# A change to a kernel

A Trainium2 kernel in raw Bass. Each change is traced through the code before it is run; then its result is given, and at the end why.

## The inputs

From the reference program:

~~~python
D_MODEL = 1024
BATCH = 1
SEQ = 1024
DEPTH = 1
DEC_BATCH = 1
DEC_SEQ = 64
PAST_LEN = 512
CHUNK = 64
EPS = 1e-6
SSD_HEADS = 8
SSD_HEAD_DIM = 64
SSD_INNER = SSD_HEADS * SSD_HEAD_DIM
SSD_GROUPS = 2
SSD_STATE = 64
CONV_W = 4
CONV_CH = SSD_INNER + 2 * SSD_GROUPS * SSD_STATE
FOX_HEADS = 4
FOX_HEAD_DIM = 64
FOX_INNER = FOX_HEADS * FOX_HEAD_DIM
FOX_BLOCK = 128
MLP_GROUPS = 4
MLP_GROUP_DIM = 64
MLP_INNER = MLP_GROUPS * MLP_GROUP_DIM
MLP_CHUNK = 128
D_MIX = SSD_INNER + FOX_INNER + MLP_INNER
PROJ_SIZES = (SSD_INNER, CONV_CH, SSD_HEADS, FOX_INNER, FOX_INNER, FOX_INNER, FOX_HEADS, MLP_INNER, MLP_INNER)
D_PROJ = SSD_INNER + CONV_CH + SSD_HEADS + 3 * FOX_INNER + FOX_HEADS + 2 * MLP_INNER
PEER_HEADS = 8
PEER_KEYS = 128
PEER_EXPERTS = PEER_KEYS * PEER_KEYS
PEER_D_KEY = 256
PEER_TOPK = 16
PEER_BLOCK = 256
kernel_name = "hymba_ssd_fox_chunkmlp_peer_stream_step"
~~~

The reference program's inputs, by name, type and shape:

~~~text
x_prompt: float32 [1, 1024, 1024]
x_sample: float32 [1, 64, 1024]
c_prompt: float32 [1, 1024]
c_sample: float32 [1, 1024]
cache_fox_k: float32 [1, 1, 512, 4, 64]
cache_fox_v: float32 [1, 1, 512, 4, 64]
cache_fox_logf: float32 [1, 1, 512, 4]
state_ssm: float32 [1, 1, 8, 64, 64]
state_conv: float32 [1, 1, 3, 768]
norm1_g: float32 [1, 1024]
norm2_g: float32 [1, 1024]
w_ada: float32 [1, 1024, 6144]
b_ada: float32 [1, 6144]
w_in: float32 [1, 1024, 2572]
conv_w: float32 [1, 4, 768]
conv_b: float32 [1, 768]
dt_bias: float32 [1, 8]
a_log: float32 [1, 8]
d_skip: float32 [1, 8]
ssd_norm_g: float32 [1, 512]
q_norm_g: float32 [1, 64]
k_norm_g: float32 [1, 64]
fgate_b: float32 [1, 4]
w_s: float32 [1, 4, 128, 128]
b_s: float32 [1, 4, 128]
w_out: float32 [1, 1024, 1024]
peer_wq: float32 [1, 1024, 2048]
peer_keys: float32 [1, 8, 2, 128, 128]
peer_u: float32 [1, 16384, 1024]
peer_v: float32 [1, 16384, 1024]
~~~

## The kernel

This version passes the check below. Parts that the changes do not touch are left out, as marked.

~~~python
from contextlib import ExitStack
import concourse.bass as bass
from concourse import mybir
F32 = mybir.dt.float32
U32 = mybir.dt.uint32
ALU = mybir.AluOpType
ACT = mybir.ActivationFunctionType
X = mybir.AxisListType.X
P = 128
DM = 1024
KD = DM // P
SEQ, TS, PAST = 1024, 64, 512
NT = SEQ // P
NPAST = PAST // P
EPS = 1e-6
H, HD, G, NS = 8, 64, 2, 64
SI = H * HD
NB = 6
FH, FD = 4, 64
CB = 6 * KD
GONE = -1e30
AUG = 97
PH, PK, TK = 8, 128, 16
NSLOT = PH * TK
RING = 8
BATCH = 2
C_XBC, C_Z, C_QK, C_UM, C_VFD = 0, 768, 1280, 1792, 2304
DPROJ = 2572
N_VFD = 268
S_BIAS, S_SIGN, S_ALOG, S_DSKIP, S_GSSD, S_GQ, S_GK, S_BS = 0, 12, 24, 32, 40, 552, 616, 680
class Chain:
    def __init__(self, eng, sem):
        self.eng, self.sem, self.base, self.n = eng, sem, 0, 0
    def __call__(self, ins):
        ins.then_inc(self.sem, 1)
        self.n += 1
        self.eng.wait_ge(self.sem, self.base + self.n)
    def loop(self, i, per, first):
        self.base, self.n = i * per + first, 0
class Steps:
    def __init__(self, eng, sem):
        self.eng, self.sem, self.n = eng, sem, 0
    def mark(self, ins):
        ins.then_inc(self.sem, 1)
        self.n += 1
    def after(self):
        self.eng.wait_ge(self.sem, self.n)
def prev(eng, sem, value):
    if not isinstance(value, int) or value > 0:
        eng.wait_ge(sem, value)
def build(nc, a, o):
    with ExitStack() as ctx:
        sems = {}
        def sb(name, shape, dt=F32):
            return ctx.enter_context(nc.sbuf_tensor(name, shape, dt))
        def sem(name):
            if name not in sems:
                sems[name] = ctx.enter_context(nc.semaphore(name))
            return sems[name]
        bank = [ctx.enter_context(nc.psum_tensor(f"bank{i}", [P, 512], F32)) for i in range(8)]
        xmid = nc.dram_tensor("xmid", [SEQ + P, DM], F32).ap()
        ident, ones, upto, after = (sb(n, [P, P]) for n in ("ident", "ones", "upto", "after"))
        maskq = sb("maskq", [P, P])
        small = sb("small", [P, 684])
        modc = sb("modc", [P, CB, 2])
        gain1, gain2 = sb("gain1", [P, KD, 2]), sb("gain2", [P, KD, 2])
# ... lines 67 to 71 left out
        N_KEYS = 2 * PH * PK
        shared = sb("shared", [P, KD * DPROJ])
        wqT = shared[:, 0:2 * PH * DM].rearrange("p (a n) -> p a n", n=DM)
        keysT = shared[:, 2 * PH * DM:2 * PH * DM + N_KEYS]
        PA = ExitStack()
        def sa(name, shape, dt=F32):
            return PA.enter_context(nc.sbuf_tensor(name, shape, dt))
        with PA:
# ... lines 80 to 101 left out
            E = sa("E", [P, H * P])
# ... lines 103 to 125 left out
            FIRST = lambda n: isinstance(n, int) and n == 0
            T_OF = lambda n: TS if FIRST(n) else P
            HIST = lambda n: n - 1 if n else NPAST
            HB = lambda n: (HIST(n) + 3) // 4
            HIST_BEFORE = lambda n: sum(FH * HB(m) for m in range(n))
            KEYS_BEFORE = lambda n: sum(FH * (HB(m) + 1) for m in range(n))
            KEY_BANK = lambda n, h, c: 5 + h % 3 if HB(n) == 0 else 6 - c if HB(n) == 1 else 5 + (c + 1) % 3
# ... lines 133 to 138 left out
                def ada(c):
                    sp.dma_start(wada[:, c % 2], wv[:, :, 512 * c:512 * c + 512]).then_inc(sem(f"ada_in{c % 2}"), 16)
# ... lines 141 to 196 left out
            def _(pool):
                pool.memset(silc[:, :, :], 0.0).then_inc(sem("silc_clear"), 1)
                for tile, value in ((ident, 0.0), (ones, 1.0), (upto, 1.0), (after, 1.0), (maskq, 0.0)):
                    pool.memset(tile[:, :], value).then_inc(pchain, 1)
                pool.wait_ge(pchain, 5)
                for tile, cmp, fill, step, chan in ((ident, ALU.not_equal, 1.0, -1, 1), (upto, ALU.is_ge, 0.0, 1, -1), (after, ALU.is_gt, 0.0, -1, 1),
                                                    (maskq, ALU.is_ge, GONE, -1, 1)):
                    last = pool.affine_select(out=tile[:, :], in_=tile[:, :], pattern=[[step, P]], compare_op=cmp, fill=fill, base=0, channel_multiplier=chan)
                last.then_inc(s_const, 1)
                pool.memset(vh[:, :, :, :], 0.0).then_inc(pchain, 1)
                pool.memset(st[:, :], 0.0).then_inc(sem("hist_clear"), 1)
                pool.wait_ge(pchain, 6)
                pool.memset(vh[:, :, :, FD:FD + 1], 1.0).then_inc(sem("hist_clear"), 1)
                pool.memset(ka[:, :, :], 0.0).then_inc(pchain, 1)
                pool.memset(qa[:, :, :], 0.0).then_inc(pchain, 1)
                pool.memset(vt[:, :, :], 1.0).then_inc(pchain, 1)
                pool.wait_ge(pchain, 9)
                pool.memset(ka[:, :, 96:97], 1.0).then_inc(pchain, 1)
                pool.memset(qa[:, :, 64:65], 1.0).then_inc(s_init, 1)
                pool.wait_ge(pchain, 10)
                pool.memset(segr[:, 0:8], 0.0).then_inc(s_init, 1)
                then = Chain(pool, sem("pool_steps"))
                mhalf = badac[:, 0:8]
                pool.wait_ge(s_mod, 1)
                then(pool.memset(mhalf, -0.5))
                def power(out, src, mean_of, made, n, done):
                    pool.wait_ge(sem(made), n + 1)
                    then(pool.tensor_scalar(out, src, 1.0 / mean_of, EPS, ALU.mult, ALU.add))
                    pool.tensor_tensor(out, out, mhalf[0:out.shape[0], 0:out.shape[1]], ALU.pow).then_inc(sem(done), 1)
                power(rstd[0:TS, :], ssum[0:TS, :], DM, "x_sq", 0, "rstd")
                for n in range(NT + 1):
                    T = T_OF(n)
                    power(qr[0:T, :], qs[0:T, :], FD, "qk_sum", n, "qk_rstd")
                    power(vr[0:T, :], var[0:T, :], 64, "v_var", n, "v_rstd")
                    if n < NT:
                        power(rstd[:, :], ssum[:, :], DM, "x_sq", n + 1, "rstd")
                    power(yr[0:T, :], ysum[0:T, :], SI, "y_sq", n, "y_rstd")
            @block.tensor
            def _(pe):
                def mod_turned(c):
                    if c == 0:
                        pe.wait_ge(sem("sel"), 1)
                    pe.wait_ge(sem("mod_row"), c + 1)
                    for b in range(4):
                        mm = pe.matmul(bank[2][:, 2 * (4 * c + b):2 * (4 * c + b) + 2], mod_row[c % 2][:, b * P:(b + 1) * P], sel[:, :], start=True, stop=True)
                    mm.then_inc(sem("mod_turned"), 1)
# ... lines 243 to 252 left out
                def turn(out, src, w):
                    return pe.transpose(out, src, ident[0:w, 0:w])
                def x_turned(n):
                    T = T_OF(n)
# ... lines 257 to 372 left out
                    def weigh(h):
                        pe.wait_ge(sem("pT_exp"), KEYS_BEFORE(n) + (HB(n) + 1) * (h + 1))
                        probs, own = ((pT, pT[:, 8, :]), (pT2, pown))[h % 2]
                        for j in range(HT):
                            pe.matmul(bank[2][0:T, h * 65:h * 65 + 65], probs[:, j, 0:T], vh[:, j, h, :], start=(j == 0), stop=False)
                        pe.matmul(bank[2][0:T, h * 65:h * 65 + 65], own[0:T, 0:T], vt[0:T, h, :], start=(HT == 0), stop=True).then_inc(sem("pv"), 1)
# ... lines 379 to 406 left out
            def _(act):
# ... lines 408 to 412 left out
                def x_gained(n):
                    T = T_OF(n)
# ... lines 415 to 506 left out
            def _(dve):
                then = Chain(dve, dchain)
                def bc(ap, shape):
                    return ap.broadcast_to(shape)
# ... lines 511 to 522 left out
                def x_scaled(n):
                    T = T_OF(n)
                    dve.wait_ge(sem("rstd"), n + 1)
                    dve.tensor_scalar(xn[0:T, :], xn[0:T, :], rstd[0:T, 0:1], None, ALU.mult).then_inc(sem("xn"), 1)
                def x_gained(n):
                    T = T_OF(n)
# ... lines 529 to 698 left out
        with ExitStack() as PB:
            def sp_(name, shape, dt=F32):
                return PB.enter_context(nc.sbuf_tensor(name, shape, dt))
# ... lines 702 to 710 left out
            mrow = [rows[:, 0, :], yout[:, :], rows[:, 1, :], xs[1][:, :], rows[:, 2, :], rows[:, 3, :]]
# ... lines 712 to 724 left out
            TB = lambda n: P if n else TS
            SLOTS = lambda n: NSLOT if n else NSLOT // 2
            BEFORE = lambda n: n * NSLOT - NSLOT // 2 if n else 0
            heads = lambda n: PH if n else PH // 2
            flat = lambda ap: ap.rearrange("p h k -> p (h k)")
            NSTAGE = NSLOT // BATCH
            AT_SQUARE, AT_H2, AT_SHIFT, AT_TURN, AT_TURNED = 6, 8, 9, 10, 11
            AT_S, AT_COPY = range(12, 44), (21, 29, 37, 45)
            SEARCH, PER_QUARTER = 22, 8
            AT_GK, AT_INDEX, AT_EXP, AT_GATES = 56, 56, 58, 59
            FOLDS = (0, 1, 2, 3, 8, 9, 10, 11, 4, 5, 6, 7, 12, 13, 14, 15)
            AFTER_TURN, AFTER_S = 9, (12, 15)
            QUARTER = lambda n, c: c if n else (0, 2, 1, 3)[c]
            S_BANK = lambda n, c: 2 + c if n else 4 + c % 2
            TURN_BANK = lambda n: 4 if n else 6
            SUM_BANK = lambda n: 0 if n % 2 else 6
            FINISH_AT = 3
            def row_source(i):
                r, k = divmod(i, KD)
                r = (1, 3, 0, 2, 4, 5)[r]
                return (gain2[:, k, r % 2:r % 2 + 1], modc[:, 24 + k, r % 2:r % 2 + 1], modc[:, 40 + k, r % 2:r % 2 + 1])[r // 2]
            def row_part_of(i):
                r, k = divmod(i, KD)
                return mrow[(1, 3, 0, 2, 4, 5)[r]][:, 512 * (k // 4):512 * (k // 4) + 512]
            def stages(n, j):
                m = NSTAGE * BATCH // SLOTS(n)
                return range(j * m, (j + 1) * m)
            @block.sync
            def _(sp):
                for half in (slice(0, TS), slice(TS, P)):
                    sp.dma_start(xs[0][half, :], xmid[SEQ:SEQ + TS, :]).then_inc(sem("xm_in"), 16)
                for n in range(NT + 1):
                    if n == 0:
                        sp.wait_ge(sem("h2"), 1)
                        sp.dma_start(xs[1][:, :], xmid[0:P, :]).then_inc(sem("xm_in"), 16)
                    sp.wait_ge(sem("y_ready"), n + 1)
                    if n + 2 <= NT:
                        sp.dma_start(xs[n % 2][:, :], xmid[(n + 1) * P:(n + 2) * P, :]).then_inc(sem("xm_in"), 16)
                    if n:
                        sp.dma_start(o["yp"][(n - 1) * P:n * P, :], yout[:, :]).then_inc(sem("y_stored"), 16)
                    else:
                        for c in range(2):
                            sp.dma_start(o["ys"][:, 512 * c:512 * c + 512], yout[TS * c:TS * c + TS, 512 * c:512 * c + 512]).then_inc(sem("y_stored"), 16)
                sp.wait_ge(sem("y_stored"), 16 * (NT + 2))
            @block.gpsimd
            def _(pool):
                pool.iota(iota[:, :], [[1, TK]], base=0, channel_multiplier=0, allow_small_or_imprecise_dtypes=True).then_inc(sem("iota"), 1)
                for n in range(NT + 1):
                    for k in range(SLOTS(n)):
                        if k == 0:
                            pool.wait_ge(sem("routed"), n + 1)
                            pool.sem_inc(sem("pool_fence"), 1)
                        pool.wait_ge(sem("slot_free"), BEFORE(n) + k + 1)
                        pool.sem_inc(sem("pool_fence"), 1)
                        pool.indirect_dma_start(ring[:, k % RING, :], None, a["uv"], bass.IndirectOffsetOnAxis(flat(eidxs[n % 2][:, :, :])[:, k:k + 1], 0)).then_inc(sem(f"landed{k % RING}"), 16)
            @block.tensor
            def _(pe):
                def row_part(i):
                    pe.wait_ge(sem("diag2"), i + 1)
                    if i >= 8:
                        pe.wait_ge(sem("row2_read"), i // 4 - 1)
                    pe.matmul(bank[6 + (i // 4) % 2][:, P * (i % 4):P * (i % 4) + P], ones[:, :], dg[:, i % 2, :], start=True, stop=True).then_inc(sem("row2"), 1)
                def front(n, stage):
                    if stage == AT_TURN:
                        pe.wait_ge(sem("h2"), n + 1)
                        prev(pe, sem("s_copied"), n * 4)
                        for k in range(KD):
                            mm = pe.transpose(bank[TURN_BANK(n) + k // 4][:, (k % 4) * P:(k % 4) * P + P], h2s[n % 2][:, k * P:(k + 1) * P], ident[:, :])
                        mm.then_inc(sem("h2T_mm"), 1)
                    if stage in AT_S:
                        c, k = divmod(AT_S.index(stage), KD)
                        if stage == AT_S[0]:
                            pe.wait_ge(sem("h2T"), n + 1)
                        if n == 0 and c >= 2 and k == 0:
                            pe.wait_ge(sem("s_copied"), c - 1)
                        q = QUARTER(n, c)
                        part = slice(0, P) if n else slice(TS * (c % 2), TS * (c % 2) + TS)
                        mm = pe.matmul(bank[S_BANK(n, c)][part, :], h2T[:, k, part], wk[:, k, 512 * q:512 * q + 512], start=(k == 0), stop=(k == KD - 1),
                                       tile_position=(0, part.start))
                        if k == KD - 1:
                            mm.then_inc(sem("s_mm"), 1)
                def peer(n, j):
                    T = TB(n)
                    if j == 0:
                        prev(pe, sem("sum_read"), n - 1)
                    for k in range(j * BATCH, (j + 1) * BATCH):
                        pe.wait_ge(sem("dg"), BEFORE(n) + k + 1)
                        for c in range(2):
                            at = 0 if n else TS * c
                            mm = pe.matmul(bank[SUM_BANK(n) + c][at:at + T, :], dg[:, k % RING, 0:T], ring[:, k % RING, DM + 512 * c:DM + 512 * c + 512],
                                           start=(k == 0), stop=(k == SLOTS(n) - 1), tile_position=(0, at))
                        mm.then_inc(sem("slot_free"), 1)
                pe.wait_ge(sem("keys_in"), 16)
                pe.wait_ge(sem("wq_in"), 16)
                for at, i in enumerate(FOLDS):
                    b = 2 * (at % 2)
                    if at >= 2:
                        pe.wait_ge(sem("folded"), at - 1)
                    for k in range(KD):
                        mm = pe.matmul(bank[b + k // 4][:, (k % 4) * P:(k % 4 + 1) * P], wqT[:, i, k * P:(k + 1) * P], cand[:, i * PK:(i + 1) * PK], start=True, stop=True)
                    mm.then_inc(sem("fold"), 1)
                    if at < KD:
                        row_part(2 * at)
                        row_part(2 * at + 1)
                    if at == AFTER_TURN:
                        front(0, AT_TURN)
                    for half in range(2):
                        if at == AFTER_S[half]:
                            pe.wait_ge(sem("folded"), 8 * half + 8)
                            for k in range(KD):
                                front(0, AT_S[KD * 2 * half + k])
                                front(0, AT_S[KD * (2 * half + 1) + k])
                for i in range(2 * KD, 6 * KD):
                    row_part(i)
                pe.wait_ge(sem("row2_read"), 12)
                pe.sem_inc(sem("slot_free"), RING)
# ... lines 841 to 847 left out
            def _(act):
                own = Steps(act, sem("act_steps"))
                def front(n, stage):
                    if stage == AT_SQUARE:
                        act.wait_ge(sem("xm_in"), 16 * n + 32)
                        if n >= 2:
                            act.wait_ge(sem("dots"), (BEFORE(n - 2) + SLOTS(n - 2)) // BATCH)
                        own.mark(act.activation(h2s[n % 2][:, :], xs[n % 2][:, :], ACT.Square, accum_out=ss2[:, :]))
                        own.after()
                        own.mark(act.activation(rs2[:, :], ss2[:, :], ACT.Ln, scale=1.0 / DM, bias=EPS))
                        own.after()
                        act.activation(rs2[:, :], rs2[:, :], ACT.Exp, scale=-0.5).then_inc(sem("rs2"), 1)
                    if stage == AT_TURNED:
                        act.wait_ge(sem("h2T_mm"), n + 1)
                        prev(act, sem("s_mm"), n * 4)
                        for c in range(2):
                            ins = act.activation(h2T[:, 4 * c:4 * c + 4, 0:P], bank[TURN_BANK(n) + c][:, :].rearrange("p (j n) -> p j n", j=4), ACT.Copy)
                        ins.then_inc(sem("h2T"), 1)
                    if stage in AT_COPY:
                        c = AT_COPY.index(stage)
                        act.wait_ge(sem("s_mm"), n * 4 + c + 1)
                        prev(act, sem("routed"), n)
                        part, at = (slice(0, P), c) if n else (slice(TS * (c % 2), TS * (c % 2) + TS), c // 2)
                        act.activation(s[part, 512 * at:512 * at + 512], bank[S_BANK(n, c)][part, :], ACT.Copy).then_inc(sem("s_copied"), 1)
                    if stage == AT_EXP:
                        act.wait_ge(sem("best"), n + 1)
                        act.activation(gks[n % 2][:, 0:heads(n), :], gks[n % 2][:, 0:heads(n), :], ACT.Exp).then_inc(sem("gk_exp"), 1)
                def peer(n, j):
                    T = TB(n)
                    token = ident if n else twice
                    gates = flat(gks[n % 2][:, :, :])
                    ks = range(j * BATCH, (j + 1) * BATCH)
                    if j == 0:
                        act.wait_ge(sem("gates"), n + 1)
                    act.wait_ge(sem("dots"), BEFORE(n) // BATCH + j + 1)
                    own.mark(act.activation(ge[:, ks[0]:ks[-1] + 1], dots[:, ks[0]:ks[-1] + 1], ACT.Gelu_apprx_tanh))
                    own.after()
                    for k in ks:
                        ins = act.activation(wt[:, k:k + 1], ge[:, k:k + 1], ACT.Copy, scale=gates[:, k:k + 1])
                    own.mark(ins)
                    own.after()
                    for k in ks:
                        act.activation(dg[:, k % RING, 0:T], token[:, 0:T], ACT.Copy, scale=wt[:, k:k + 1]).then_inc(sem("dg"), 1)
                for at, i in enumerate(FOLDS):
                    b = 2 * (at % 2)
                    act.wait_ge(sem("fold"), at + 1)
                    for c in range(2):
                        ins = act.activation(wk[:, 4 * c:4 * c + 4, i * PK:(i + 1) * PK], bank[b + c][:, :].rearrange("p (k n) -> p k n", k=4), ACT.Copy)
                    ins.then_inc(sem("folded"), 1)
                    if at == 2:
                        front(0, AT_SQUARE)
                    if at == AFTER_TURN:
                        front(0, AT_TURNED)
                    for half in range(2):
                        if at == AFTER_S[half]:
                            front(0, AT_COPY[2 * half])
                            front(0, AT_COPY[2 * half + 1])
                for i in range(2 * KD, 6 * KD):
                    if i == 2 * KD:
                        act.wait_ge(sem("diag2"), i)
                    act.wait_ge(sem("row2"), i - 1)
                    act.activation(dg[:, i % 2, :], ident[:, :], ACT.Identity, scale=row_source(i)).then_inc(sem("diag2"), 1)
                    if i % 4 == 3:
                        act.wait_ge(sem("row2"), i + 1)
                        act.activation(row_part_of(i), bank[6 + (i // 4) % 2][:, :], ACT.Copy).then_inc(sem("row2_read"), 1)
                front(0, AT_EXP)
                for n in range(NT + 1):
                    for j in range(SLOTS(n) // BATCH):
                        peer(n, j)
                        if n < NT:
# ... lines 918 to 920 left out
            def _(dve):
                own = Steps(dve, sem("dve_steps"))
                for i in range(2 * KD):
                    if i >= 2:
                        dve.wait_ge(sem("row2"), i - 1)
                    dve.tensor_scalar(dg[:, i % 2, :], ident[:, :], row_source(i), None, ALU.mult).then_inc(sem("diag2"), 1)
                    if i % 4 == 3:
                        dve.wait_ge(sem("row2"), i + 1)
                        dve.tensor_copy(row_part_of(i), bank[6 + (i // 4) % 2][:, :]).then_inc(sem("row2_read"), 1)
                dve.wait_ge(sem("row2_read"), 4)
                dve.wait_ge(sem("iota"), 1)
                own.mark(dve.tensor_tensor(twice[:, :], ident[:, 0:TS], ident[:, TS:P], ALU.add))
                def top16(vals, work, rows_of, width, step):
                    v, ix = vals
                    half = slice(0, 8) if step < 3 else slice(8, 16)
                    for i in rows_of:
                        seg = work[:, i * width:(i + 1) * width]
                        if step in (0, 3):
                            ins = dve.max(v[:, i, half], seg)
                        elif step in (1, 4):
                            ins = dve.max_index(ix[:, i, half], v[:, i, half], seg)
                        else:
                            ins = dve.match_replace(seg, v[:, i, half], seg, 2 * GONE)
                    own.mark(ins)
# ... lines 945 to 959 left out
                def looked_up(c, i, step):
                    hs, at, e = slice(2 * c, 2 * c + 2), (af, bf)[i], (e1, e2)[i]
                    part = s[:, 512 * c:512 * c + 512]
                    s4 = part.rearrange("p (h a b) -> p h a b", h=2, a=TK)
                    own.after()
                    if step == 0:
                        ins = dve.tensor_tensor(part.rearrange("p (a b) -> p a b", b=TK), at[:, hs].rearrange("p h k -> p (h k)").unsqueeze(2).broadcast_to([P, 2 * TK, TK]),
                                                iota[:, :].unsqueeze(1).broadcast_to([P, 2 * TK, TK]), ALU.is_equal)
                    elif step == 1:
                        ins = dve.tensor_tensor(s4, s4, tf[:, 4 * c:4 * c + 4].rearrange("p (h i) a -> p h i a", i=2)[:, :, i, :].unsqueeze(2).broadcast_to([P, 2, TK, TK]), ALU.mult)
                    else:
                        ins = dve.tensor_reduce(e[:, hs], s4, X, ALU.add)
                    own.mark(ins)
                def search(n, c, step):
                    rows4, heads2 = range(4 * c, 4 * c + 4), range(2 * c, 2 * c + 2)
                    if step == 0:
                        dve.wait_ge(sem("s_copied"), n * 4 + c + 1 if n else 2 * c + 2)
                        top16((tv, ti), s, rows4, PK, 0)
                    elif step < 5:
                        own.after()
                        top16((tv, ti), s, rows4, PK, step)
                    elif step == 5:
                        pairs(c)
                        own.after()
                        top16((bs, bp), cand, heads2, TK * TK, 0)
                    else:
                        for half in (2 * step - 11, 2 * step - 10):
                            own.after()
                            top16((bs, bp), cand, heads2, TK * TK, half)
                def tail(c, step, last):
                    if step == 0:
                        where(c)
                    if last and step < 2:
                        for part in range(3):
                            looked_up(c, step, part)
                    elif not last:
                        if step < 3:
                            looked_up(c, 0, step)
                        elif step == 3:
                            looked_up(c, 1, 0)
                            looked_up(c, 1, 1)
                        else:
                            looked_up(c, 1, 2)
                def front(n, stage):
                    hn = heads(n)
                    ci = 0 if n else 1
                    h2, gk = h2s[n % 2], gks[n % 2]
                    if stage == AT_H2:
                        dve.wait_ge(sem("rs2"), n + 1)
                        own.mark(dve.scalar_tensor_tensor(h2[:, :], xs[n % 2][:, :], rs2[:, 0:1], mrow[ci][:, :], ALU.mult, ALU.mult))
                    if stage == AT_SHIFT:
                        own.after()
                        dve.tensor_tensor(h2[:, :], h2[:, :], mrow[2 + ci][:, :], ALU.add).then_inc(sem("h2"), 1)
                    for c in range(hn // 2):
                        step = stage - SEARCH - PER_QUARTER * c
                        if 8 <= step < 13:
                            tail(c, step - 8, c == hn // 2 - 1)
                        if 0 <= step < 8:
                            search(n, c, step)
                    if stage == AT_GK:
                        own.after()
                        dve.tensor_tensor(gk[:, 0:hn], bs[:, 0:hn], bs[:, 0:hn, 0:1].broadcast_to([P, hn, TK]), ALU.subtract).then_inc(sem("best"), 1)
                    if stage == AT_INDEX:
                        own.after()
                        dve.scalar_tensor_tensor(eidxs[n % 2][:, 0:hn], e1[:, 0:hn], float(PK), e2[:, 0:hn], ALU.mult, ALU.add).then_inc(sem("routed"), 1)
                    if stage == AT_GATES:
                        dve.wait_ge(sem("gk_exp"), n + 1)
                        own.mark(dve.tensor_reduce(gsum[:, 0:hn], gk[:, 0:hn], X, ALU.add))
                        own.after()
                        own.mark(dve.reciprocal(gsum[:, 0:hn], gsum[:, 0:hn]))
                        own.after()
                        dve.tensor_tensor(gk[:, 0:hn], gk[:, 0:hn], gsum[:, 0:hn].unsqueeze(2).broadcast_to([P, hn, TK]), ALU.mult).then_inc(sem("gates"), 1)
                def peer(n, j):
                    for k in range(j * BATCH, (j + 1) * BATCH):
                        sl = k % RING
                        dve.wait_ge(sem(f"landed{sl}"), (BEFORE(n) // RING + k // RING + 1) * 16)
                        ins = dve.tensor_tensor_reduce(ring[:, sl, 0:DM], ring[:, sl, 0:DM], h2s[n % 2][:, :], 1.0, 0.0, ALU.mult, ALU.add, dots[:, k:k + 1])
                    ins.then_inc(sem("dots"), 1)
                def finish(n):
                    T = TB(n)
                    ci = 0 if n else 1
                    dve.wait_ge(sem("slot_free"), BEFORE(n) + SLOTS(n) + RING)
                    if n:
                        dve.wait_ge(sem("y_stored"), n * 16 + 16)
                    for c in range(2):
                        part, cols = slice(0 if n else TS * c, P if n else TS * c + TS), slice(512 * c, 512 * c + 512)
                        ins = dve.tensor_tensor(yout[part, cols], bank[SUM_BANK(n) + c][part, :], mrow[4 + ci][part, cols], ALU.mult)
                    ins.then_inc(sem("sum_read"), 1)
                    dve.wait_ge(sem("sum_read"), n + 1)
                    if n:
                        dve.tensor_tensor(yout[:, :], yout[:, :], xs[n % 2][:, :], ALU.add).then_inc(sem("y_ready"), 1)
                    else:
                        for c in range(2):
                            part, cols = slice(TS * c, TS * c + TS), slice(512 * c, 512 * c + 512)
                            ins = dve.tensor_tensor(yout[part, cols], yout[part, cols], xs[0][part, cols], ALU.add)
                        ins.then_inc(sem("y_ready"), 1)
                for stage in range(NSTAGE):
                    front(0, stage)
                dve.wait_ge(sem("row2_read"), 12)
                for n in range(NT + 1):
                    for j in range(SLOTS(n) // BATCH):
# ... lines 1061 to 1063 left out
                        if n < NT:
# ... lines 1065 to 1067 left out
def kernel(**x):
# ... lines 1069 to 1072 left out
    fold = lambda v: v.reshape(-1, P).T
# ... lines 1074 to 1095 left out
    a = {n: nc.dram_tensor(f"in_{n}", v.shape, F32, kind="ExternalInput").ap() for n, v in arrays.items()}
    o = {n: nc.dram_tensor(f"out_{n}", s, F32, kind="ExternalOutput").ap() for n, s in outs.items()}
# ... lines 1098 to 1102 left out
    heads = lambda s: s.reshape(1, 1, -1, FH, FD)
# ... lines 1104 to 1106 left out
~~~

## The check

Each version is built for the chip and then run in the instruction-level simulator with its race detector on. The run must end, and the outputs must be finite and agree with the reference within bounds. A version can fail by a data race, a semaphore race, a deadlock, NaN or inf, wrong values, a read of memory that it has not written, or a refusal by the build. The simulator fills memory that was never written with NaN and refuses most reads of bytes that still belong to an earlier tile.

## Change 1, to the kernel above

~~~diff
--- before.py
+++ after.py
@@ -708,7 +708,8 @@
             h2T = sp_("h2T", [P, KD, P])
             dg = sp_("dg", [P, RING, P])
             yout = sp_("yout", [P, DM])
-            mrow = [rows[:, 0, :], yout[:, :], rows[:, 1, :], xs[1][:, :], rows[:, 2, :], rows[:, 3, :]]
+            GAIN, SHIFT, GATE_S, GATE_P = range(4)
+            rowdiag = lambda i: (xs[1], yout, h2s[1])[i // KD][:, P * (i % KD):P * (i % KD) + P] if i < 3 * KD else dg[:, i % KD, :]
             iota = sp_("iota", [P, TK])
             twice = sp_("twice", [P, TS])
             tv, tf = sp_("tv", [P, 2 * PH, TK]), sp_("tf", [P, 2 * PH, TK])
@@ -731,21 +732,16 @@
             AT_SQUARE, AT_H2, AT_SHIFT, AT_TURN, AT_TURNED = 6, 8, 9, 10, 11
             AT_S, AT_COPY = range(12, 44), (21, 29, 37, 45)
             SEARCH, PER_QUARTER = 22, 8
-            AT_GK, AT_INDEX, AT_EXP, AT_GATES = 56, 56, 58, 59
+            AT_INDEX, AT_EXP, AT_GATES = 56, 58, 59
             FOLDS = (0, 1, 2, 3, 8, 9, 10, 11, 4, 5, 6, 7, 12, 13, 14, 15)
-            AFTER_TURN, AFTER_S = 9, (12, 15)
-            QUARTER = lambda n, c: c if n else (0, 2, 1, 3)[c]
-            S_BANK = lambda n, c: 2 + c if n else 4 + c % 2
-            TURN_BANK = lambda n: 4 if n else 6
+            NF = len(FOLDS) // 2
             SUM_BANK = lambda n: 0 if n % 2 else 6
             FINISH_AT = 3
+            SECOND_HALF = 2 * TK // BATCH
+            LAST_INDEX, LAST_EXP, LAST_GATES = 9, 10, 11
             def row_source(i):
                 r, k = divmod(i, KD)
-                r = (1, 3, 0, 2, 4, 5)[r]
-                return (gain2[:, k, r % 2:r % 2 + 1], modc[:, 24 + k, r % 2:r % 2 + 1], modc[:, 40 + k, r % 2:r % 2 + 1])[r // 2]
-            def row_part_of(i):
-                r, k = divmod(i, KD)
-                return mrow[(1, 3, 0, 2, 4, 5)[r]][:, 512 * (k // 4):512 * (k // 4) + 512]
+                return (gain2[:, k, 0:1], modc[:, 24 + k, 0:1], modc[:, 40 + k, 1:2], modc[:, 40 + k, 0:1])[r]
             def stages(n, j):
                 m = NSTAGE * BATCH // SLOTS(n)
                 return range(j * m, (j + 1) * m)
@@ -755,7 +751,7 @@
                     sp.dma_start(xs[0][half, :], xmid[SEQ:SEQ + TS, :]).then_inc(sem("xm_in"), 16)
                 for n in range(NT + 1):
                     if n == 0:
-                        sp.wait_ge(sem("h2"), 1)
+                        sp.wait_ge(sem("row2"), 4 * KD)
                         sp.dma_start(xs[1][:, :], xmid[0:P, :]).then_inc(sem("xm_in"), 16)
                     sp.wait_ge(sem("y_ready"), n + 1)
                     if n + 2 <= NT:
@@ -771,8 +767,8 @@
                 pool.iota(iota[:, :], [[1, TK]], base=0, channel_multiplier=0, allow_small_or_imprecise_dtypes=True).then_inc(sem("iota"), 1)
                 for n in range(NT + 1):
                     for k in range(SLOTS(n)):
-                        if k == 0:
-                            pool.wait_ge(sem("routed"), n + 1)
+                        if k == 0 or n == 0 and k == 2 * TK:
+                            pool.wait_ge(sem("routed"), n + 2 if n else k // (2 * TK) + 1)
                             pool.sem_inc(sem("pool_fence"), 1)
                         pool.wait_ge(sem("slot_free"), BEFORE(n) + k + 1)
                         pool.sem_inc(sem("pool_fence"), 1)
@@ -781,26 +777,21 @@
             def _(pe):
                 def row_part(i):
                     pe.wait_ge(sem("diag2"), i + 1)
-                    if i >= 8:
+                    if i >= 8 and i % 4 == 0:
                         pe.wait_ge(sem("row2_read"), i // 4 - 1)
-                    pe.matmul(bank[6 + (i // 4) % 2][:, P * (i % 4):P * (i % 4) + P], ones[:, :], dg[:, i % 2, :], start=True, stop=True).then_inc(sem("row2"), 1)
+                    pe.matmul(bank[6 + (i // 4) % 2][:, P * (i % 4):P * (i % 4) + P], ones[:, :], rowdiag(i), start=True, stop=True).then_inc(sem("row2"), 1)
                 def front(n, stage):
                     if stage == AT_TURN:
                         pe.wait_ge(sem("h2"), n + 1)
                         prev(pe, sem("s_copied"), n * 4)
                         for k in range(KD):
-                            mm = pe.transpose(bank[TURN_BANK(n) + k // 4][:, (k % 4) * P:(k % 4) * P + P], h2s[n % 2][:, k * P:(k + 1) * P], ident[:, :])
+                            mm = pe.transpose(bank[4 + k // 4][:, (k % 4) * P:(k % 4) * P + P], h2s[n % 2][:, k * P:(k + 1) * P], ident[:, :])
                         mm.then_inc(sem("h2T_mm"), 1)
                     if stage in AT_S:
                         c, k = divmod(AT_S.index(stage), KD)
                         if stage == AT_S[0]:
                             pe.wait_ge(sem("h2T"), n + 1)
-                        if n == 0 and c >= 2 and k == 0:
-                            pe.wait_ge(sem("s_copied"), c - 1)
-                        q = QUARTER(n, c)
-                        part = slice(0, P) if n else slice(TS * (c % 2), TS * (c % 2) + TS)
-                        mm = pe.matmul(bank[S_BANK(n, c)][part, :], h2T[:, k, part], wk[:, k, 512 * q:512 * q + 512], start=(k == 0), stop=(k == KD - 1),
-                                       tile_position=(0, part.start))
+                        mm = pe.matmul(bank[2 + c][:, :], h2T[:, k, 0:P], wk[:, k, 512 * c:512 * c + 512], start=(k == 0), stop=(k == KD - 1))
                         if k == KD - 1:
                             mm.then_inc(sem("s_mm"), 1)
                 def peer(n, j):
@@ -816,28 +807,46 @@
                         mm.then_inc(sem("slot_free"), 1)
                 pe.wait_ge(sem("keys_in"), 16)
                 pe.wait_ge(sem("wq_in"), 16)
-                for at, i in enumerate(FOLDS):
-                    b = 2 * (at % 2)
+                def fold(at):
+                    i, b = FOLDS[at], 2 * (at % 2)
                     if at >= 2:
                         pe.wait_ge(sem("folded"), at - 1)
+                        pe.wait_ge(sem("folded_dve"), min(at - 1, NF))
                     for k in range(KD):
                         mm = pe.matmul(bank[b + k // 4][:, (k % 4) * P:(k % 4 + 1) * P], wqT[:, i, k * P:(k + 1) * P], cand[:, i * PK:(i + 1) * PK], start=True, stop=True)
                     mm.then_inc(sem("fold"), 1)
-                    if at < KD:
-                        row_part(2 * at)
-                        row_part(2 * at + 1)
-                    if at == AFTER_TURN:
-                        front(0, AT_TURN)
-                    for half in range(2):
-                        if at == AFTER_S[half]:
-                            pe.wait_ge(sem("folded"), 8 * half + 8)
-                            for k in range(KD):
-                                front(0, AT_S[KD * 2 * half + k])
-                                front(0, AT_S[KD * (2 * half + 1) + k])
-                for i in range(2 * KD, 6 * KD):
+                def sample_scores(half):
+                    pe.wait_ge(sem("folded"), NF * (half + 1))
+                    if half:
+                        pe.wait_ge(sem("s_copied"), 2)
+                    for k in range(KD):
+                        for c in range(2):
+                            q, part = 2 * c + half, slice(TS * c, TS * c + TS)
+                            mm = pe.matmul(bank[4 + c][part, :], h2T[:, k, part], wk[:, k, 512 * q:512 * q + 512], start=(k == 0), stop=(k == KD - 1), tile_position=(0, TS * c))
+                            if k == KD - 1:
+                                mm.then_inc(sem("s_mm"), 1)
+                for at in range(NF):
+                    fold(at)
+                pe.wait_ge(sem("x_normed"), 1)
+                for k in range(KD):
+                    mm = pe.transpose(bank[6 + k // 4][:, (k % 4) * P:(k % 4) * P + P], h2s[0][:, k * P:(k + 1) * P], ident[:, :])
+                mm.then_inc(sem("h2T_mm"), 1)
+                fold(NF)
+                pe.wait_ge(sem("folded_dve"), NF)
+                pe.wait_ge(sem("h2T"), 1)
+                pe.wait_ge(sem("h2T_low"), 1)
+                sample_scores(0)
+                for k in range(KD):
+                    mm = pe.transpose(bank[6 + k // 4][:, (k % 4) * P:(k % 4) * P + P], h2T[:, k, :], ident[:, :])
+                mm.then_inc(sem("h2_back"), 1)
+                for at in range(NF + 1, 2 * NF):
+                    fold(at)
+                pe.sem_inc(sem("slot_free"), RING)
+                sample_scores(1)
+                pe.wait_ge(sem("h2"), 1)
+                for i in range(4 * KD):
                     row_part(i)
-                pe.wait_ge(sem("row2_read"), 12)
-                pe.sem_inc(sem("slot_free"), RING)
+                pe.wait_ge(sem("row2_read"), 8)
                 for n in range(NT + 1):
                     for j in range(SLOTS(n) // BATCH):
                         peer(n, j)
@@ -859,26 +868,25 @@
                         act.activation(rs2[:, :], rs2[:, :], ACT.Exp, scale=-0.5).then_inc(sem("rs2"), 1)
                     if stage == AT_TURNED:
                         act.wait_ge(sem("h2T_mm"), n + 1)
-                        prev(act, sem("s_mm"), n * 4)
+                        act.wait_ge(sem("s_mm"), n * 4)
                         for c in range(2):
-                            ins = act.activation(h2T[:, 4 * c:4 * c + 4, 0:P], bank[TURN_BANK(n) + c][:, :].rearrange("p (j n) -> p j n", j=4), ACT.Copy)
+                            ins = act.activation(h2T[:, 4 * c:4 * c + 4, 0:P], bank[4 + c][:, :].rearrange("p (j n) -> p j n", j=4), ACT.Copy)
                         ins.then_inc(sem("h2T"), 1)
                     if stage in AT_COPY:
                         c = AT_COPY.index(stage)
                         act.wait_ge(sem("s_mm"), n * 4 + c + 1)
-                        prev(act, sem("routed"), n)
-                        part, at = (slice(0, P), c) if n else (slice(TS * (c % 2), TS * (c % 2) + TS), c // 2)
-                        act.activation(s[part, 512 * at:512 * at + 512], bank[S_BANK(n, c)][part, :], ACT.Copy).then_inc(sem("s_copied"), 1)
+                        act.wait_ge(sem("routed"), n + 1)
+                        act.activation(s[:, 512 * c:512 * c + 512], bank[2 + c][:, :], ACT.Copy).then_inc(sem("s_copied"), 1)
                     if stage == AT_EXP:
-                        act.wait_ge(sem("best"), n + 1)
-                        act.activation(gks[n % 2][:, 0:heads(n), :], gks[n % 2][:, 0:heads(n), :], ACT.Exp).then_inc(sem("gk_exp"), 1)
+                        act.wait_ge(sem("best"), n + 2)
+                        act.activation(gks[n % 2][:, :, :], gks[n % 2][:, :, :], ACT.Exp).then_inc(sem("gk_exp"), 1)
                 def peer(n, j):
                     T = TB(n)
                     token = ident if n else twice
                     gates = flat(gks[n % 2][:, :, :])
                     ks = range(j * BATCH, (j + 1) * BATCH)
-                    if j == 0:
-                        act.wait_ge(sem("gates"), n + 1)
+                    if j == 0 or n == 0 and j == SECOND_HALF:
+                        act.wait_ge(sem("gates"), n + 2 if n else j // SECOND_HALF + 1)
                     act.wait_ge(sem("dots"), BEFORE(n) // BATCH + j + 1)
                     own.mark(act.activation(ge[:, ks[0]:ks[-1] + 1], dots[:, ks[0]:ks[-1] + 1], ACT.Gelu_apprx_tanh))
                     own.after()
@@ -888,46 +896,67 @@
                     own.after()
                     for k in ks:
                         act.activation(dg[:, k % RING, 0:T], token[:, 0:T], ACT.Copy, scale=wt[:, k:k + 1]).then_inc(sem("dg"), 1)
-                for at, i in enumerate(FOLDS):
-                    b = 2 * (at % 2)
+                def folded(at):
+                    i, b = FOLDS[at], 2 * (at % 2)
                     act.wait_ge(sem("fold"), at + 1)
-                    for c in range(2):
+                    for c in range(1 if at < NF else 2):
                         ins = act.activation(wk[:, 4 * c:4 * c + 4, i * PK:(i + 1) * PK], bank[b + c][:, :].rearrange("p (k n) -> p k n", k=4), ACT.Copy)
                     ins.then_inc(sem("folded"), 1)
-                    if at == 2:
-                        front(0, AT_SQUARE)
-                    if at == AFTER_TURN:
-                        front(0, AT_TURNED)
-                    for half in range(2):
-                        if at == AFTER_S[half]:
-                            front(0, AT_COPY[2 * half])
-                            front(0, AT_COPY[2 * half + 1])
-                for i in range(2 * KD, 6 * KD):
-                    if i == 2 * KD:
-                        act.wait_ge(sem("diag2"), i)
-                    act.wait_ge(sem("row2"), i - 1)
-                    act.activation(dg[:, i % 2, :], ident[:, :], ACT.Identity, scale=row_source(i)).then_inc(sem("diag2"), 1)
-                    if i % 4 == 3:
-                        act.wait_ge(sem("row2"), i + 1)
-                        act.activation(row_part_of(i), bank[6 + (i // 4) % 2][:, :], ACT.Copy).then_inc(sem("row2_read"), 1)
-                front(0, AT_EXP)
+                def sample_copied(half):
+                    for c in range(2):
+                        part = slice(TS * c, TS * c + TS)
+                        act.wait_ge(sem("s_mm"), 2 * half + c + 1)
+                        act.activation(s[part, 512 * half:512 * half + 512], bank[4 + c][part, :], ACT.Copy).then_inc(sem("s_copied"), 1)
+                def sample_exp(half):
+                    hs = slice(2 * half, 2 * half + 2)
+                    act.wait_ge(sem("best"), half + 1)
+                    act.activation(gks[0][:, hs, :], gks[0][:, hs, :], ACT.Exp).then_inc(sem("gk_exp"), 1)
+                folded(0)
+                folded(1)
+                front(0, AT_SQUARE)
+                for at in range(2, NF):
+                    folded(at)
+                act.wait_ge(sem("h2T_mm"), 1)
+                for k in range(4, KD):
+                    ins = act.activation(h2T[:, k, :], bank[7][:, (k - 4) * P:(k - 3) * P], ACT.Identity, scale=gain2[:, k, 1:2], bias=modc[:, 24 + k, 1:2])
+                ins.then_inc(sem("h2T"), 1)
+                folded(NF)
+                sample_copied(0)
+                act.wait_ge(sem("h2_back"), 1)
+                for c in range(2):
+                    ins = act.activation(h2s[0][:, 512 * c:512 * c + 512], bank[6 + c][:, :], ACT.Copy)
+                ins.then_inc(sem("h2"), 1)
+                for at in range(NF + 1, 2 * NF):
+                    folded(at)
+                sample_exp(0)
+                sample_copied(1)
+                for i in range(0, 4 * KD, 4):
+                    act.wait_ge(sem("row2"), i + 4)
+                    act.activation(rows[:, i // KD, P * (i % KD):P * (i % KD) + 512], bank[6 + (i // 4) % 2][:, :], ACT.Copy).then_inc(sem("row2_read"), 1)
                 for n in range(NT + 1):
                     for j in range(SLOTS(n) // BATCH):
                         peer(n, j)
+                        if n == 0 and j == LAST_EXP:
+                            sample_exp(1)
                         if n < NT:
                             for stage in stages(n, j):
                                 front(n + 1, stage)
             @block.vector
             def _(dve):
                 own = Steps(dve, sem("dve_steps"))
-                for i in range(2 * KD):
-                    if i >= 2:
-                        dve.wait_ge(sem("row2"), i - 1)
-                    dve.tensor_scalar(dg[:, i % 2, :], ident[:, :], row_source(i), None, ALU.mult).then_inc(sem("diag2"), 1)
-                    if i % 4 == 3:
-                        dve.wait_ge(sem("row2"), i + 1)
-                        dve.tensor_copy(row_part_of(i), bank[6 + (i // 4) % 2][:, :]).then_inc(sem("row2_read"), 1)
-                dve.wait_ge(sem("row2_read"), 4)
+                for at in range(NF):
+                    i, b = FOLDS[at], 2 * (at % 2)
+                    for d in range(4 * at, 4 * at + 4):
+                        dve.tensor_scalar(rowdiag(d), ident[:, :], row_source(d), None, ALU.mult).then_inc(sem("diag2"), 1)
+                    dve.wait_ge(sem("fold"), at + 1)
+                    dve.tensor_copy(wk[:, 4:8, i * PK:(i + 1) * PK], bank[b + 1][:, :].rearrange("p (k n) -> p k n", k=4)).then_inc(sem("folded_dve"), 1)
+                    if at == NF - 2:
+                        dve.wait_ge(sem("rs2"), 1)
+                        dve.tensor_scalar(h2s[0][:, :], xs[0][:, :], rs2[:, 0:1], None, ALU.mult).then_inc(sem("x_normed"), 1)
+                dve.wait_ge(sem("h2T_mm"), 1)
+                for k in range(4):
+                    ins = dve.tensor_scalar(h2T[:, k, :], bank[6][:, k * P:(k + 1) * P], gain2[:, k, 1:2], modc[:, 24 + k, 1:2], ALU.mult, ALU.add)
+                ins.then_inc(sem("h2T_low"), 1)
                 dve.wait_ge(sem("iota"), 1)
                 own.mark(dve.tensor_tensor(twice[:, :], ident[:, 0:TS], ident[:, TS:P], ALU.add))
                 def top16(vals, work, rows_of, width, step):
@@ -1000,35 +1029,37 @@
                             looked_up(c, 1, 1)
                         else:
                             looked_up(c, 1, 2)
+                def chosen(n, hs):
+                    gk, nh = gks[n % 2], hs.stop - hs.start
+                    own.after()
+                    dve.scalar_tensor_tensor(eidxs[n % 2][:, hs], e1[:, hs], float(PK), e2[:, hs], ALU.mult, ALU.add).then_inc(sem("routed"), 1)
+                    dve.tensor_tensor(gk[:, hs], bs[:, hs], bs[:, hs, 0:1].broadcast_to([P, nh, TK]), ALU.subtract).then_inc(sem("best"), 1)
+                def gated(n, hs, times):
+                    gk, nh = gks[n % 2], hs.stop - hs.start
+                    dve.wait_ge(sem("gk_exp"), times)
+                    own.mark(dve.tensor_reduce(gsum[:, hs], gk[:, hs], X, ALU.add))
+                    own.after()
+                    own.mark(dve.reciprocal(gsum[:, hs], gsum[:, hs]))
+                    own.after()
+                    dve.tensor_tensor(gk[:, hs], gk[:, hs], gsum[:, hs].unsqueeze(2).broadcast_to([P, nh, TK]), ALU.mult).then_inc(sem("gates"), 1)
                 def front(n, stage):
-                    hn = heads(n)
-                    ci = 0 if n else 1
                     h2, gk = h2s[n % 2], gks[n % 2]
                     if stage == AT_H2:
                         dve.wait_ge(sem("rs2"), n + 1)
-                        own.mark(dve.scalar_tensor_tensor(h2[:, :], xs[n % 2][:, :], rs2[:, 0:1], mrow[ci][:, :], ALU.mult, ALU.mult))
+                        own.mark(dve.scalar_tensor_tensor(h2[:, :], xs[n % 2][:, :], rs2[:, 0:1], rows[:, GAIN, :], ALU.mult, ALU.mult))
                     if stage == AT_SHIFT:
                         own.after()
-                        dve.tensor_tensor(h2[:, :], h2[:, :], mrow[2 + ci][:, :], ALU.add).then_inc(sem("h2"), 1)
-                    for c in range(hn // 2):
+                        dve.tensor_tensor(h2[:, :], h2[:, :], rows[:, SHIFT, :], ALU.add).then_inc(sem("h2"), 1)
+                    for c in range(4):
                         step = stage - SEARCH - PER_QUARTER * c
                         if 8 <= step < 13:
-                            tail(c, step - 8, c == hn // 2 - 1)
+                            tail(c, step - 8, c == 3)
                         if 0 <= step < 8:
                             search(n, c, step)
-                    if stage == AT_GK:
-                        own.after()
-                        dve.tensor_tensor(gk[:, 0:hn], bs[:, 0:hn], bs[:, 0:hn, 0:1].broadcast_to([P, hn, TK]), ALU.subtract).then_inc(sem("best"), 1)
                     if stage == AT_INDEX:
-                        own.after()
-                        dve.scalar_tensor_tensor(eidxs[n % 2][:, 0:hn], e1[:, 0:hn], float(PK), e2[:, 0:hn], ALU.mult, ALU.add).then_inc(sem("routed"), 1)
+                        chosen(n, slice(0, PH))
                     if stage == AT_GATES:
-                        dve.wait_ge(sem("gk_exp"), n + 1)
-                        own.mark(dve.tensor_reduce(gsum[:, 0:hn], gk[:, 0:hn], X, ALU.add))
-                        own.after()
-                        own.mark(dve.reciprocal(gsum[:, 0:hn], gsum[:, 0:hn]))
-                        own.after()
-                        dve.tensor_tensor(gk[:, 0:hn], gk[:, 0:hn], gsum[:, 0:hn].unsqueeze(2).broadcast_to([P, hn, TK]), ALU.mult).then_inc(sem("gates"), 1)
+                        gated(n, slice(0, PH), n + 2)
                 def peer(n, j):
                     for k in range(j * BATCH, (j + 1) * BATCH):
                         sl = k % RING
@@ -1036,14 +1067,12 @@
                         ins = dve.tensor_tensor_reduce(ring[:, sl, 0:DM], ring[:, sl, 0:DM], h2s[n % 2][:, :], 1.0, 0.0, ALU.mult, ALU.add, dots[:, k:k + 1])
                     ins.then_inc(sem("dots"), 1)
                 def finish(n):
-                    T = TB(n)
-                    ci = 0 if n else 1
                     dve.wait_ge(sem("slot_free"), BEFORE(n) + SLOTS(n) + RING)
                     if n:
                         dve.wait_ge(sem("y_stored"), n * 16 + 16)
                     for c in range(2):
                         part, cols = slice(0 if n else TS * c, P if n else TS * c + TS), slice(512 * c, 512 * c + 512)
-                        ins = dve.tensor_tensor(yout[part, cols], bank[SUM_BANK(n) + c][part, :], mrow[4 + ci][part, cols], ALU.mult)
+                        ins = dve.tensor_tensor(yout[part, cols], bank[SUM_BANK(n) + c][part, :], rows[part, GATE_P if n else GATE_S, cols], ALU.mult)
                     ins.then_inc(sem("sum_read"), 1)
                     dve.wait_ge(sem("sum_read"), n + 1)
                     if n:
@@ -1053,14 +1082,31 @@
                             part, cols = slice(TS * c, TS * c + TS), slice(512 * c, 512 * c + 512)
                             ins = dve.tensor_tensor(yout[part, cols], yout[part, cols], xs[0][part, cols], ALU.add)
                         ins.then_inc(sem("y_ready"), 1)
-                for stage in range(NSTAGE):
-                    front(0, stage)
-                dve.wait_ge(sem("row2_read"), 12)
+                def sample_second(j):
+                    if j < 8:
+                        search(0, 1, j)
+                    elif j < LAST_INDEX + 1:
+                        tail(1, j - 8, True)
+                    if j == LAST_INDEX:
+                        chosen(0, slice(2, 4))
+                    if j == LAST_GATES:
+                        gated(0, slice(2, 4), 2)
+                for step in range(8):
+                    search(0, 0, step)
+                tail(0, 0, True)
+                tail(0, 1, True)
+                chosen(0, slice(0, 2))
+                gated(0, slice(0, 2), 1)
+                dve.wait_ge(sem("h2"), 1)
                 for n in range(NT + 1):
                     for j in range(SLOTS(n) // BATCH):
                         peer(n, j)
                         if n and j == FINISH_AT:
                             finish(n - 1)
+                        if n == 0 and j <= LAST_GATES:
+                            sample_second(j)
+                        if n == 0 and j == 4:
+                            dve.wait_ge(sem("row2_read"), 8)
                         if n < NT:
                             for stage in stages(n, j):
                                 front(n + 1, stage)
~~~

### Trace

1. The hunks in order.
   - Row tables: `mrow` goes; `rowdiag(i)` places 32 diagonals in xs[1], yout, h2s[1] and the eight dg slots.
   - Constants: the bank lambdas go, and NF = 8, SECOND_HALF = 16 and LAST_* = 9, 10, 11 come in.
   - Sync: the xs[1] load waits row2 >= 32.
   - Pool: two `routed` waits for n = 0.
   - PE: `fold`, `sample_scores`, transposes through banks 6 and 7 and back, and `slot_free` raised before the row parts.
   - ACT: `folded`, `sample_copied`, `sample_exp`, h2s[0] written back, rows copied.
   - DVE: diagonals, half of each early fold copy, `x_normed`, low h2T, then `chosen`, `gated` and `sample_second`.

2. Do the row tables keep their meaning? For n = 0 the old `mrow[ci]` used index 1 of gain2, modc 24 and modc 40. The new `gain2[:, k, 1:2]` and `modc[:, 24 + k, 1:2]` do the same in h2T. The new row 2 is `modc[:, 40 + k, 1:2]` = GATE_S, and row 3 uses index 0 = GATE_P. The values agree.

3. Can a diagonal be overwritten before PE reads it? d runs 0..31, four per `at`: 0..7 in xs[1], 8..15 in yout, 16..23 in h2s[1], 24..31 in dg. The sync load waits `row2`, 4 * KD = 32. ACT writes dg in peer and h2s[1] in AT_SQUARE only after its last `act.wait_ge(sem("row2"), i + 4)` with i = 28, which is 32. yout is rewritten in finish(0), after slot_free reaches 72, which needs PE peers that follow the row parts. Closed.

4. Fold banks. at = 0 uses banks 0 and 1, at = 1 uses 2 and 3, at = 2 uses 0 and 1 again. fold(2) waits folded >= 1 and folded_dve >= 1. fold(9) waits folded >= 8 and folded_dve >= min(8, 8), so both readers of at = 7 are done. fold(15) waits folded >= 14, which means at = 0..13 are done. ACT reads bank b and DVE bank b + 1, different banks. From at = 8 ACT copies both. No collision.

5. Sample scores. Half 0 takes q = 0 and 2, wk columns 0..511 and 1024..1535, blocks i = 0..3 and 8..11, which are FOLDS[0:8]. folded >= 8 and folded_dve >= 8 cover both writers. Half 1 takes q = 1 and 3, blocks 4..7 and 12..15, behind folded >= 16. Outputs go to bank 4 partitions 0..63 and bank 5 partitions 64..127, matching tile_position. Half 1 waits s_copied >= 2 before reusing the banks.

6. Banks 6 and 7 and h2s[0]. The first transposes follow x_normed; DVE reads bank 6 and ACT bank 7. PE waits h2T and h2T_low before transposing back into those banks. ACT overwrites h2s[0] after h2_back. `row_part(0)` waits h2 >= 1. Row parts alternate banks every four: i = 8 waits row2_read 1, i = 28 waits 6. peer(0) waits 8. All ordered.

7. Counts for the split route. `routed`, `best`, `gk_exp` and `gates` each get two increments for n = 0, so block n completes at n + 2. Pool waits 1 at k = 0, 2 at k = 32, 3 for n = 1. AT_COPY for block 1 waits routed >= 2, the second sample chosen at j = 9; ACT reaches stage 21 at j = 10. sample_exp(1) at j = 10 waits best 2. gated at j = 11 waits gk_exp 2. DVE then begins search(1, 0, 0), stage 22, in the same j = 11 after it. Closed.

8. Deadlock? DVE peers j = 0..3 need eight landed slots, which need slot_free = 8 and routed = 1. ACT's sample_exp(0) needs best 1, issued before those peers. search(0, 1, 0) needs s_copied 4, from sample_scores(1) on PE and then ACT. Before peer(0, 4) can land, PE must finish the row parts, which need diag2 (early) and ACT's rows. DVE's row2_read wait sits at j = 4, just before AT_H2 (stage 8) reads rows. No cycle.

9. cand is still the fold operand while `pairs(0)` runs. Heads 0 and 1 of [.., 256] span columns 0..511, keys i = 0..3. Folds 9..15 read keys 5..7 and 12..15. The body of `pairs` is left out; by its heads2 use the ranges are disjoint. Heads 2 and 3 follow s_copied 4, after all folds.

10. The moved `pe.sem_inc(sem("slot_free"), RING)`. Before, it followed `pe.wait_ge(sem("row2_read"), 12)`, which proves that row parts issued after all the folds have completed. Now it follows `fold(at)` for at = 9..15 directly, and the wait folded >= 16 comes after it, inside sample_scores(1). What does slot_free protect at the start? Where is ring?

11. Ring's definition is left out. Its shape is [P, 8, 2048] by its slices: 65,536 bytes per partition. shared is 8 * 2572 * 4 = 82,304 bytes, and wk is at least 8 * 2048 * 4 = 65,536. Together they make 213,376 bytes, over the roughly 208 KiB (212,992) that the Trainium skill's SBUF page gives as usable, before xs, rows and cand. wk and wqT are both live in the folds, so ring most likely lies on wqT, which is also exactly 16 * 1024 * 4 = 65,536 bytes. That would explain why the initial RING credit waited for the folds.

12. Under that layout slot 7 covers wqT columns 14336..16383, that is i = 14 and 15, FOLDS[14] and [15]. Pool's k = 7 load waits slot_free >= 8, met by the sem_inc, and routed >= 1, which depends only on the first half's scores. PE's last observed completion before the sem_inc is folded >= 14, so at = 14 and 15 may be in flight, reading `wqT[:, i, k * P:(k + 1) * P]`. The Trainium skill's PSUM page says that a semaphore operation runs on the sequencer, which waits only for prior instructions to be dispatched, so a trailing increment is no completion signal. In-order matmuls do not help, since the increment is not on a matmul. The DMA write and those reads have no ordering edge.

13. Other waits removed: finish keeps slot_free and sum_read; AT_TURN keeps s_copied n * 4; h2T reuse has s_mm 4 for n = 1, after the back transposes. Nothing else opens.

14. Weighing: values, counts, banks and progress close. The remaining fault is the early slot credit, letting a gather overwrite wqT blocks 14 and 15 unordered with the last folds. In practice the gather lands after them, so values would likely hold, but a race detector judges order. The doubt is ring's hidden placement and how the simulator orders a PE sem_inc after earlier matmuls. The forecast is a data race.

Verdict before the run: it fails with a data race (chance of passing: 39 in 100).

### Result

The version failed with a data race.

~~~text
RaceCondition: Single-core race (core 0)
WRITE(shared) without proper synchronization with prior op READ(shared) which is PE instruction #2149, but this WRITE is only synchronized with PE instructions through #2148. The current op is SDMA packets on SWDGE queue 0 (qPoolDynamic) engines 0,1,2,3,4,5,6,7,8,9,10,11,12,13,14,15 (#7 on engine 0).
Prior Instruction I-10731 :  PE Matmult wait:S[folded_dve]>=8 out=[dt.float32@bank0_set:[[512, 128], [1, 128]]] in=[dt.float32@shared_set+18176:[[20576, 128], [1, 128]], dt.float32@shared_set+14336:[[20576, 128], [1, 128]]] start_tensor_calc=True stop_tensor_calc=True tile_size=(128, 128) tile_position=(0, 0) 
Current Instruction I-5133 :  PL DMACopy out=[dt.float32@shared_set+14336:[[20576, 128], [1, 2048]]] in=[dt.float32@in_uv_set:[[2048, 16384], [1, 2048]], dt.uint32@eidx_even_set+7:[[128, 128], [1, 1]], R[Pool_last_index_5131]] queue=qPoolDynamic mode=Copy oob_is_err=True cce_op=AluOpType.bypass single_packet=False ant_dge_precooked=False  update:S[landed7]+=16
~~~

## Trying a fix

Step 12 found it. The DMA updating `landed7` writes `shared` at +14336 while PE #2149 reads that offset for `FOLDS[14]`; its keys at +18176 equal 16384 + 14 * 128. Synchronization through #2148 is `folded` >= 14. The slot credit needs `folded` >= 16 first.

~~~diff
--- before.py
+++ after.py
@@ -842,4 +842,5 @@
                 for at in range(NF + 1, 2 * NF):
                     fold(at)
+                pe.wait_ge(sem("folded"), 2 * NF)
                 pe.sem_inc(sem("slot_free"), RING)
                 sample_scores(1)
~~~

ACT raises `folded` to 16 only after `fold` reaches 16, an increment on the last fold matmul, so the credit now follows every read of `wqT`. ACT needs no slot to get there, and `sample_scores(1)` already waits for the same count, so no cycle or new count arises. The credit still precedes the row parts. The remaining risk is a second fault in left-out bodies such as `pairs` and `where`, or in the split sample route; a pass is likelier than not. Chance of passing: 77 in 100.

The patched version passed the check.

The run confirms that the added wait clears the reported race and that no further fault shows in the simulator; the patched version was not run on a chip. The patch cures the fault: the credit now follows the last readers of `wqT`. Given up is any gather during the last folds, also into slots 0 to 6, whose blocks `folded` >= 14 already covers. The credit still precedes the row parts. `sem_inc` could equally follow `sample_scores(1)`.

## Why change 1 failed

The deciding rule is on the Trainium skill's PSUM page: a sequencer increment waits only until earlier engine instructions are dispatched, not until they complete. Before the change, `row2_read` >= 12 stood ahead of the credit, and ACT issues its last row copies after every `folded` copy. A chip has the same hazard; whether data would actually be corrupted there was not run.

The trace in hindsight. Steps 10 to 12 decided it. Steps 10 and 12 hold, and so does the placement that step 11 reached. Step 11 placed the ring on `wqT` by inference, since its definition is left out; the destination in the message bears it out for slot 7. Step 11 is wrong to count `cand` as room beyond `shared`: the fold reads `cand[:, i * PK:(i + 1) * PK]`, and the message shows that operand in `shared` at +18176. The message also answers step 14's doubt about a bare `sem_inc` after matmuls: the checker did not take it as ordering them. Step 14's "In practice the gather lands after them" is a guess that no run tested.

Step 1 is too wide where it says that "the bank lambdas go", since `SUM_BANK` stays. Step 9 rested partly on the left-out `pairs`; the passing run reported no race there. The trace named no second fault, and the run of the patched version showed none.

To carry over. When a credit that frees aliased memory is moved earlier, name what holds it until the last access to every byte that the credited slots overwrite has completed. That may be a wait before it on a completion count, or the increment may sit on the last matmul itself. A bare increment after matmuls is no completion signal.
